# Regrouped S5 kernel-matrix and output matmuls by partition half, with the matching y store, and relocated waits around the expert FFN loops

A Trainium2 kernel in raw Bass, reviewed for correctness before it was run.

## The reference

~~~python
import math
import jax, jax.numpy as jnp
from jax import lax
import numpy as np
D_MODEL = 1024
BATCH = 1
SEQ = 512
DEPTH = 2
D_MIX = D_MODEL
S5_WIDTH = D_MIX // 4
S5_GROUP = 16
S5_GROUPS = S5_WIDTH // S5_GROUP
S5_STATE = 64
CONV_WIDTH = D_MIX // 4
CONV_K = 3
HG_WIDTH = D_MIX // 2
HG_HEAD_DIM = 128
HG_HEADS = HG_WIDTH // HG_HEAD_DIM
HG_CHUNK = 64
IN_SPLITS = (S5_WIDTH, CONV_WIDTH, CONV_WIDTH, CONV_WIDTH, HG_WIDTH, HG_WIDTH, HG_WIDTH, HG_WIDTH)
D_IN = S5_WIDTH + 3 * CONV_WIDTH + 4 * HG_WIDTH
D_FF = (7 * D_MODEL) // 2
N_EXPERTS = 8
TOP_K = 2
MOE_BLOCK = 128
N_DENSE = (DEPTH + 1) // 2
N_MOE = DEPTH // 2
NORM_EPS = 1e-6
DT_MIN = 1e-3
DT_MAX = 1e-1
LB_FLOOR = 1e-30
kernel_name = "hybrid_s5_conv_hgrn2_moe"
F32 = jnp.float32
def rmsnorm(x, g):
    x32 = x.astype(F32)
    y = x32 * lax.rsqrt(jnp.mean(x32 * x32, axis=-1, keepdims=True) + NORM_EPS)
    return (y * g.astype(F32)).astype(x.dtype)
def split_cols(h):
    parts, off = [], 0
    for w in IN_SPLITS:
        parts.append(h[..., off:off + w])
        off += w
    return parts
def _diag_scan_op(e1, e2):
    a1, b1 = e1
    a2, b2 = e2
    return a1 * a2, a2 * b1 + b2
def s5_mixer(u, lam_re, lam_im, log_dt, b_re, b_im, c_re, c_im, d, w_glu):
    bsz, L, _ = u.shape
    ug = u.astype(F32).reshape(bsz, L, S5_GROUPS, S5_GROUP)
    lam = lax.complex(lam_re.astype(F32), lam_im.astype(F32))
    dt = jnp.exp(log_dt.astype(F32))[:, None]
    lam_bar = jnp.exp(lam * dt)
    b = lax.complex(b_re.astype(F32), b_im.astype(F32))
    b_bar = ((lam_bar - 1.0) / lam)[..., None] * b
    bu = jnp.einsum('gpc,blgc->blgp', b_bar, ug.astype(jnp.complex64))
    a = jnp.broadcast_to(lam_bar, bu.shape)
    _, states = lax.associative_scan(_diag_scan_op, (a, bu), axis=1)
    c = lax.complex(c_re.astype(F32), c_im.astype(F32))
    y = jnp.real(jnp.einsum('gcp,blgp->blgc', c, states)) + d.astype(F32).reshape(S5_GROUPS, S5_GROUP) * ug
    y = jax.nn.gelu(y.reshape(bsz, L, S5_WIDTH))
    return y * jax.nn.sigmoid(y @ w_glu.astype(F32))
def conv_mixer(gate_b, gate_c, v, conv_w):
    z = gate_c * v
    L = z.shape[1]
    zp = jnp.pad(z, ((0, 0), (CONV_K - 1, 0), (0, 0)))
    y = zp[:, 0:L] * conv_w[0]
    for k in range(1, CONV_K):
        y = y + zp[:, k:k + L] * conv_w[k]
    return gate_b * y
def hgrn2_mixer(q, f_pre, i_val, gate, lb, norm_g):
    bsz, L, _ = q.shape
    n_chunks = L // HG_CHUNK
    def heads(t):
        return t.astype(F32).reshape(bsz, n_chunks, HG_CHUNK, HG_HEADS, HG_HEAD_DIM).transpose(1, 0, 3, 2, 4)
    lbh = jnp.clip(lb.astype(F32), 0.0, 1.0 - 1e-6).reshape(HG_HEADS, 1, HG_HEAD_DIM)
    fp = heads(f_pre)
    log_f = jnp.logaddexp(jnp.log(jnp.maximum(lbh, LB_FLOOR)), jnp.log1p(-lbh) + jax.nn.log_sigmoid(fp))
    k = (1.0 - lbh) * jax.nn.sigmoid(-fp)
    qh = jax.nn.silu(heads(q))
    vh = heads(i_val)
    mask = jnp.tril(jnp.ones((HG_CHUNK, HG_CHUNK), dtype=bool))[:, :, None]
    def step(state, inp):
        qc, kc, vc, lfc = inp
        b = jnp.cumsum(lfc, axis=2)
        o_inter = jnp.einsum('bhtk,bhkv->bhtv', qc * jnp.exp(b), state)
        diff = b[:, :, :, None, :] - b[:, :, None, :, :]
        decay = jnp.where(mask, jnp.exp(jnp.where(mask, diff, 0.0)), 0.0)
        scores = jnp.einsum('bhtk,bhtsk,bhsk->bhts', qc, decay, kc)
        o = o_inter + jnp.einsum('bhts,bhsv->bhtv', scores, vc)
        b_last = b[:, :, -1:, :]
        state = jnp.exp(b_last[:, :, 0, :])[..., None] * state + jnp.einsum('bhsk,bhsv->bhkv', kc * jnp.exp(b_last - b), vc)
        return state, o
    s0 = jnp.zeros((bsz, HG_HEADS, HG_HEAD_DIM, HG_HEAD_DIM), F32)
    _, o = lax.scan(step, s0, (qh, k, vh, log_f))
    o = o.transpose(1, 0, 3, 2, 4).reshape(bsz, L, HG_HEADS, HG_HEAD_DIM)
    o = rmsnorm(o, norm_g.reshape(HG_HEADS, HG_HEAD_DIM)).reshape(bsz, L, HG_WIDTH)
    return o * jax.nn.silu(gate.astype(F32))
def swiglu(h, w1, w3, w2):
    return (jax.nn.silu(h @ w1) * (h @ w3)) @ w2
def moe_swiglu(h, router, w1, w3, w2):
    T = h.shape[0]
    logits = h.astype(F32) @ router.astype(F32)
    top_val, top_idx = lax.top_k(logits, TOP_K)
    gates = jax.nn.softmax(top_val, axis=-1)
    flat_e = top_idx.reshape(-1)
    flat_tok = jnp.arange(T * TOP_K, dtype=jnp.int32) // TOP_K
    flat_g = gates.reshape(-1)
    order = jnp.argsort(flat_e)
    se, stok, sg = flat_e[order], flat_tok[order], flat_g[order]
    counts = jnp.zeros((N_EXPERTS,), jnp.int32).at[flat_e].add(1)
    padded = (counts + MOE_BLOCK - 1) // MOE_BLOCK * MOE_BLOCK
    start = jnp.cumsum(counts) - counts
    pend = jnp.cumsum(padded)
    pstart = pend - padded
    dest = pstart[se] + jnp.arange(T * TOP_K, dtype=jnp.int32) - start[se]
    n_blk = -(-(T * TOP_K) // MOE_BLOCK) + N_EXPERTS
    slot_tok = jnp.full((n_blk * MOE_BLOCK,), T, jnp.int32).at[dest].set(stok)
    slot_g = jnp.zeros((n_blk * MOE_BLOCK,), F32).at[dest].set(sg)
    blk_e = jnp.clip(jnp.searchsorted(pend, jnp.arange(n_blk, dtype=jnp.int32) * MOE_BLOCK, side='right'), 0, N_EXPERTS - 1)
    xs = jnp.take(h, slot_tok, axis=0, mode='fill', fill_value=0).reshape(n_blk, MOE_BLOCK, -1)
    def run_block(args):
        xb, e = args
        return swiglu(xb, w1[e], w3[e], w2[e])
    yb = lax.map(run_block, (xs, blk_e)).reshape(n_blk * MOE_BLOCK, -1)
    yb = yb * slot_g[:, None].astype(yb.dtype)
    return jnp.zeros_like(h).at[slot_tok].add(yb, mode='drop')
def setup_inputs(seed: int = 0) -> dict:
    key = jax.random.key(seed)
    ks = jax.random.split(key, 32)
    def nrm(k, shape, scale):
        return jax.random.normal(k, shape, F32) * scale
    def gain(k, shape):
        return 1.0 + 0.02 * jax.random.normal(k, shape, F32)
    return {
        "x": nrm(ks[0], (BATCH, SEQ, D_MODEL), 1.0),
        "attn_norm": gain(ks[1], (DEPTH, D_MODEL)),
        "ffn_norm": gain(ks[2], (DEPTH, D_MODEL)),
        "final_norm": gain(ks[3], (D_MODEL,)),
        "w_in": nrm(ks[4], (DEPTH, D_MODEL, D_IN), D_MODEL ** -0.5),
        "w_out": nrm(ks[5], (DEPTH, D_MIX, D_MODEL), D_MIX ** -0.5),
        "s5_lambda_re": -0.5 + 0.01 * jax.random.normal(ks[6], (DEPTH, S5_GROUPS, S5_STATE), F32),
        "s5_lambda_im": jnp.pi * jnp.arange(S5_STATE, dtype=F32) + 0.01 * jax.random.normal(ks[7], (DEPTH, S5_GROUPS, S5_STATE), F32),
        "s5_log_dt": jax.random.uniform(ks[8], (DEPTH, S5_GROUPS), F32, minval=math.log(DT_MIN), maxval=math.log(DT_MAX)),
        "s5_b_re": nrm(ks[9], (DEPTH, S5_GROUPS, S5_STATE, S5_GROUP), (2 * S5_GROUP) ** -0.5),
        "s5_b_im": nrm(ks[10], (DEPTH, S5_GROUPS, S5_STATE, S5_GROUP), (2 * S5_GROUP) ** -0.5),
        "s5_c_re": nrm(ks[11], (DEPTH, S5_GROUPS, S5_GROUP, S5_STATE), S5_STATE ** -0.5),
        "s5_c_im": nrm(ks[12], (DEPTH, S5_GROUPS, S5_GROUP, S5_STATE), S5_STATE ** -0.5),
        "s5_d": nrm(ks[13], (DEPTH, S5_WIDTH), 1.0),
        "s5_glu": nrm(ks[14], (DEPTH, S5_WIDTH, S5_WIDTH), S5_WIDTH ** -0.5),
        "s5_out_norm": gain(ks[15], (DEPTH, S5_WIDTH)),
        "conv_w": nrm(ks[16], (DEPTH, CONV_K, CONV_WIDTH), CONV_K ** -0.5),
        "conv_out_norm": gain(ks[17], (DEPTH, CONV_WIDTH)),
        "hg_lower_bounds": nrm(ks[18], (DEPTH, HG_WIDTH), 0.1),
        "hg_out_norm": gain(ks[19], (DEPTH, HG_WIDTH)),
        "ffn_w1": nrm(ks[20], (N_DENSE, D_MODEL, D_FF), D_MODEL ** -0.5),
        "ffn_w3": nrm(ks[21], (N_DENSE, D_MODEL, D_FF), D_MODEL ** -0.5),
        "ffn_w2": nrm(ks[22], (N_DENSE, D_FF, D_MODEL), D_FF ** -0.5),
        "moe_router": nrm(ks[23], (N_MOE, D_MODEL, N_EXPERTS), D_MODEL ** -0.5),
        "moe_w1": nrm(ks[24], (N_MOE, N_EXPERTS, D_MODEL, D_FF), D_MODEL ** -0.5),
        "moe_w3": nrm(ks[25], (N_MOE, N_EXPERTS, D_MODEL, D_FF), D_MODEL ** -0.5),
        "moe_w2": nrm(ks[26], (N_MOE, N_EXPERTS, D_FF, D_MODEL), D_FF ** -0.5),
    }
def reference(x, attn_norm, ffn_norm, final_norm, w_in, w_out,
              s5_lambda_re, s5_lambda_im, s5_log_dt, s5_b_re, s5_b_im, s5_c_re, s5_c_im,
              s5_d, s5_glu, s5_out_norm, conv_w, conv_out_norm, hg_lower_bounds, hg_out_norm,
              ffn_w1, ffn_w3, ffn_w2, moe_router, moe_w1, moe_w3, moe_w2):
    lb_soft = jax.nn.softmax(hg_lower_bounds.astype(F32), axis=0)
    lb_all = jnp.cumsum(lb_soft, axis=0) - lb_soft[0]
    h = x
    bsz, L, _ = x.shape
    for l in range(DEPTH):
        hn = rmsnorm(h, attn_norm[l])
        u, cb, cc, cv, hq, hf, hi, hgate = split_cols(hn @ w_in[l])
        y_s5 = s5_mixer(u, s5_lambda_re[l], s5_lambda_im[l], s5_log_dt[l], s5_b_re[l], s5_b_im[l],
                        s5_c_re[l], s5_c_im[l], s5_d[l], s5_glu[l])
        y_s5 = rmsnorm(y_s5, s5_out_norm[l])
        y_conv = rmsnorm(conv_mixer(cb, cc, cv, conv_w[l]), conv_out_norm[l])
        y_hg = hgrn2_mixer(hq, hf, hi, hgate, lb_all[l], hg_out_norm[l])
        mix = jnp.concatenate([y_s5.astype(h.dtype), y_conv.astype(h.dtype), y_hg.astype(h.dtype)], axis=-1)
        h = h + mix @ w_out[l]
        hn = rmsnorm(h, ffn_norm[l])
        j = l // 2
        if l % 2 == 0:
            ff = swiglu(hn, ffn_w1[j], ffn_w3[j], ffn_w2[j])
        else:
            ff = moe_swiglu(hn.reshape(bsz * L, D_MODEL), moe_router[j], moe_w1[j], moe_w3[j], moe_w2[j]).reshape(bsz, L, D_MODEL)
        h = h + ff
    return rmsnorm(h, final_norm)
_drawn_inputs = setup_inputs
def setup_inputs(seed=0):
    import zlib
    import numpy as np
    out = dict(_drawn_inputs(seed))
    spreads = {}
    factors = {'final_norm': 27.186,
     's5_lambda_re': 200.0,
     'conv_out_norm': 3.462,
     'hg_lower_bounds': 19.255,
     'ffn_norm': 3.037,
     's5_lambda_im': 13.358,
     's5_log_dt': 30.424,
     's5_b_re': 14.315,
     's5_b_im': 26.198,
     's5_c_re': 16.143,
     's5_c_im': 11.549,
     's5_out_norm': 4.299,
     'hg_out_norm': 4.534}
    for name, (base, spread) in spreads.items():
        noise = np.random.default_rng([zlib.crc32(name.encode()), seed]).standard_normal(out[name].shape)
        drawn = base * np.exp(spread * noise) if base else spread * noise
        out[name] = __import__('jax').numpy.asarray(drawn.astype(out[name].dtype))
    for name, factor in factors.items():
        out[name] = (out[name] * factor).astype(out[name].dtype)
    return out
~~~

## The kernel before

This version failed with a data race:

~~~text
PsumBankConflict: PSUM bank conflict (core 0): PE WRITE(bank4) and the earlier PE WRITE(bank4) both use PSUM bank 4, partitions 0-31, and nothing orders them: the earlier instruction is PE instruction #90 and engine PE is only synchronized with PE instructions through #76. PSUM collision: two Tensor Engine matmuls from different row tiles (stationary operands at SBUF partitions 0 and 64, tiling mode 64x32) write the same PSUM bank quadrant (partitions 0-15 and 0-15) without ordering. The PE array runs different row tiles of one tiling mode concurrently; on trn2 this is NRT error 1004 (PSUM_COLLISION) at 4 or more fp32 columns per matmul and silently wrong sums at 1-2 columns. Order the two with a semaphore wait, or put them on different banks. (neuron-cc's scheduler fences such pairs, in a pass concourse does not run; Tile serializes the accesses to each PSUM bank.)
Prior Instruction I-647 :  PE Matmult out=[dt.float32@bank4_set:[[512, 16], [1, 128]]] in=[dt.float32@scr_set+11392:[[24200, 64], [1, 128]], dt.float32@bb_set+128:[[256, 64], [1, 16]]] start_tensor_calc=False stop_tensor_calc=True tile_size=(64, 32) tile_position=(0, 0) 
Current Instruction I-648 :  PE Matmult out=[dt.float32@bank4_set+128:[[512, 16], [1, 128]]] in=[dt.float32@scr_set+1559040:[[24200, 64], [1, 128]], dt.float32@bb_set+16384:[[256, 64], [1, 16]]] start_tensor_calc=True stop_tensor_calc=False tile_size=(64, 32) tile_position=(64, 0) 
~~~

Parts that the change does not touch are left out, as marked.

~~~python
from contextlib import ExitStack
import concourse.bass as bass
from concourse import mybir
P = 128
T = 512
D = 1024
DK = D // P
DEPTH = 2
S5_G, S5_C, S5_N = 16, 16, 64
S5_T = 8
S5_NC = T // S5_T
PAIRS = S5_G // 2
HEADS = 4
CH = 128
NCH = T // CH
LEVELS = [64, 32, 16, 8, 4, 2, 1]
FF = 3584
FT = FF // P
GJ = 7
NG = FT // GJ
E = 8
A_SLOTS, B_SLOTS = 7, 4
A_W, B_W = DK * P, 2 * DK * P
W2_W = 2 * GJ * P
EVACS = 28
EPS = 1e-6
WIDTHS = (128, 160, 208, 512)
ALU = mybir.AluOpType
ACT = mybir.ActivationFunctionType
AX_X = mybir.AxisListType.X
# ... lines 31 to 33 left out
PARAMS = [("attn_norm", DK), ("ffn_norm", DK), ("final_norm", DK), ("lam_re", PAIRS), ("lam_im", PAIRS),
# ... lines 35 to 37 left out
PCOL, NPAR = {}, 0
# ... lines 39 to 41 left out
CONSTS = [("ones", P), ("ident", P), ("before", P), ("tri8", 64), ("iota", T), ("scan", T), ("slot", 4), ("eps", 1),
          ("halfpi", 1)]
CCOL, NCON = {}, 0
# ... lines 45 to 47 left out
SEMS = """
# ... lines 49 to 63 left out
def build(nc, x, win, wout, w13a, w2a, w13e, w2e, par, glu, router, const, masks, out):
    u_dram = nc.dram_tensor("u_dram", (DEPTH, 2, P, S5_T, S5_NC), F32, kind="Internal").ap()
    y_dram = nc.dram_tensor("y_dram", (DEPTH, S5_G, S5_C, S5_T, S5_NC), F32, kind="Internal").ap()
    with ExitStack() as ctx:
        def sb(name, shape, dt=F32):
            return ctx.enter_context(nc.sbuf_tensor(name, shape, dt))
        S = {n: ctx.enter_context(nc.semaphore(n)) for n in SEMS}
        a_full = [ctx.enter_context(nc.semaphore(f"a_full{i}")) for i in range(A_SLOTS)]
        b_full = [ctx.enter_context(nc.semaphore(f"b_full{i}")) for i in range(B_SLOTS)]
        bank = [ctx.enter_context(nc.psum_tensor(f"bank{i}", [P, T], F32)) for i in range(8)]
        h = sb("h", [P, DK, T])
        xn = sb("xn", [P, DK, T])
        A = sb("A", [P, A_SLOTS, A_W])
        B = sb("B", [P, B_SLOTS, B_W])
# ... lines 78 to 88 left out
        C = lambda n: con[:, CCOL[n][0]:CCOL[n][1]]
        PR = lambda l, n: parm[:, l, PCOL[n][0]:PCOL[n][1]]
# ... lines 91 to 98 left out
        EB = [cut(14336, 2048), cut(16384, 2048)]
# ... lines 100 to 105 left out
        cp = [cut(10240 + i * CPn, CPn).rearrange("p (q s c) -> p q s c", q=PAIRS, s=S5_T + 1) for i in range(2)]
        Wst = EB[0].rearrange("p (q r s c) -> p q r s c", q=PAIRS, r=2, s=S5_T)
        Wtmp = EB[1][:, 0:CPn]
        Kst = EB[1].rearrange("p (g m) -> p g m", g=S5_G)
        us = EB[0][:, 0:1024].rearrange("p (j s n) -> p j s n", j=2, s=S5_T)
        U = EB[0][:, 1024:2048].rearrange("p (g n) -> p g n", g=S5_G)
        X = R5[:, 0:1024].rearrange("p (r q n) -> p r q n", r=2, q=PAIRS)
        t1 = EB[1][:, 0:1024].rearrange("p (r q n) -> p r q n", r=2, q=PAIRS)
        t2 = EB[1][:, 1024:2048].rearrange("p (r q n) -> p r q n", r=2, q=PAIRS)
        Ysb = EB[1][:, 0:1024].rearrange("p (g n) -> p g n", g=S5_G)
        ych = EB[0][:, 0:1024].rearrange("p (j s n) -> p j s n", j=2, s=S5_T)
        yg = EB[1][:, 1024:2048].rearrange("p (j t) -> p j t", j=2)
        ysg = EB[0][:, 1024:2048].rearrange("p (j t) -> p j t", j=2)
# ... lines 119 to 122 left out
        EV = [e.rearrange("p (h t) -> p h t", h=HEADS) for e in EB]
        PT = R3.rearrange("p (h t) -> p h t", h=HEADS)
# ... lines 125 to 132 left out
        yt = cut(0, 4096).rearrange("p (s d) -> p s d", s=4)
        ye = cut(5120, 4096).rearrange("p (m t) -> p m t", m=DK)
        xtok = cut(9216, 4096).rearrange("p (i d) -> p i d", i=4)
        sel = cut(13312, 2048).rearrange("p (i t) -> p i t", i=4)
        G = cut(15360, 2048).rearrange("p (s t) -> p s t", s=4)
# ... lines 138 to 161 left out
        def _(sp):
# ... lines 163 to 166 left out
            slot_tiles = [2, 4, 6, 8, 10, 12, 14, 16, 20, 24, 26, 28]
            def groups(l, w13_src, w2_src, gi, n):
                for i in range(2 * GJ):
                    sp.wait_ge(S["w13"], 2 * GJ * n + i + 1)
                    sp.dma_start(A[:, i % A_SLOTS, :], w13_src(gi, i)).then_inc(a_full[i % A_SLOTS], 16)
                for s in range(B_SLOTS):
                    if s == 0:
                        sp.wait_ge(S["wout"], DK * (l + 1))
                    sp.wait_ge(S["y_ready"], DK * n + 2 * s + 2)
                    sp.dma_start(B[:, s, 0:W2_W], w2_src(gi, s)).then_inc(b_full[s], 16)
            for l in range(DEPTH):
                for n in range(16):
                    if n >= B_SLOTS:
                        sp.wait_ge(S["proj_ready"], EVACS * l + slot_tiles[n - B_SLOTS])
                    elif l > 0:
                        sp.wait_ge(S["y_ready"], DK * NG + 2 * n + 2)
                    sp.dma_start(B[:, n % B_SLOTS, :], win[l, n] if n < 12 else wout[l, n - 12]
                                 ).then_inc(b_full[n % B_SLOTS], 16)
# ... lines 185 to 188 left out
                if l == 0:
                    with sp.Fori(0, NG) as gi:
                        groups(l, lambda a, i: w13a[bass.ds(a, 1), i].rearrange("a p c -> (a p) c"),
                               lambda a, s: w2a[bass.ds(a, 1), s].rearrange("a p c -> (a p) c"), gi, gi)
                else:
                    with sp.Fori(0, E * NG) as gi:
                        groups(l, lambda a, i: w13e[bass.ds(a, 1), i].rearrange("a p c -> (a p) c"),
                               lambda a, s: w2e[bass.ds(a, 1), s].rearrange("a p c -> (a p) c"), gi, gi + NG)
            for m in range(DK):
                sp.wait_ge(S["out_ready"], m + 1)
                sp.dma_start(out[m], sq[:, m, :]).then_inc(S["out_done"], 16)
            sp.wait_ge(S["out_done"], 16 * DK)
        @block.gpsimd
        def _(pool):
            link = chain(pool, S["pool"])
            for l in range(DEPTH):
                if l > 0:
                    pool.wait_ge(S["y_cnt"], 2 + DK * NG * l)
                    pool.wait_ge(S["squares"], DK * (2 * l + 1))
                link(nc.gpsimd.memset(R3, 0.0))
                pool.wait_ge(S["s5_k_evac"], 4 * (l + 1))
                for r in range(S5_T):
                    nc.gpsimd.dma_start(Tm[r * S5_C:(r + 1) * S5_C, :, (S5_T - 1 - r) * S5_C:P],
                                        Kst[0:S5_C, :, 0:(r + 1) * S5_C]).then_inc(S["s5_T_in"], 16)
                pool.wait_ge(S["s5_us"], l + 1)
                nc.gpsimd.dma_start(u_dram[l].rearrange("j p s n -> p j s n"), us).then_inc(S["s5_u_out"], 16)
                pool.wait_ge(S["s5_u_out"], 16 * (l + 1))
                for r in range(S5_T):
                    nc.gpsimd.dma_start(U[r * S5_C:(r + 1) * S5_C, :, :],
                                        u_dram[l, :, :, S5_T - 1 - r, :].rearrange("j (g c) n -> c (j g) n", c=S5_C)
                                        ).then_inc(S["s5_u_in"], 16)
                pool.wait_ge(S["s5_y_evac"], 2 * (l + 1))
                for t in range(S5_T):
                    nc.gpsimd.dma_start(y_dram[l, :, :, t, :].rearrange("g c n -> c g n"),
                                        Ysb[t * S5_C:(t + 1) * S5_C, :, :]).then_inc(S["s5_y_out"], 16)
                pool.wait_ge(S["s5_y_out"], 16 * S5_T * (l + 1))
                nc.gpsimd.dma_start(ych, y_dram[l].rearrange("(j g) c s n -> (g c) j s n", j=2)
                                    ).then_inc(S["s5_y_in"], 16)
        @block.tensor
        def _(pe):
            mm = nc.tensor.matmul
            def norm_sums(n):
                for kk in range(DK):
                    pe.wait_ge(S["squares"], DK * n + kk + 1)
                    i = mm(bank[4][:], ones, sq[:, kk, :], start=(kk == 0), stop=(kk == DK - 1))
                i.then_inc(S["sums"], 1)
            def projection(l, idx, n_slot, first, tok=None):
                if EVACS * l + idx >= 4:
                    pe.wait_ge(S["proj_evac"], EVACS * l + idx - 3)
                s = n_slot % B_SLOTS
                if first:
                    pe.wait_ge(b_full[s], 16 * (n_slot // B_SLOTS + 1 + 8 * l))
                return s
            def channel_tiles(l, idx, slots):
                for n_slot in slots:
                    for m in range(2):
                        s = projection(l, idx, n_slot, m == 0)
                        for kk in range(DK):
                            i = mm(bank[idx % 4][:], B[:, s, (m * DK + kk) * P:(m * DK + kk + 1) * P], xn[:, kk, :],
                                   start=(kk == 0), stop=(kk == DK - 1))
                        i.then_inc(S["proj_ready"], 1)
                        idx += 1
            def value_tiles(l, idx, slots):
                for n_slot in slots:
                    for c in range(NCH):
                        s = projection(l, idx, n_slot, c == 0)
                        wv = B[:, s, :].rearrange("p (m k c) -> p k m c", m=2, k=DK)
                        for kk in range(DK):
                            i = mm(bank[idx % 4][:, 0:256], xn[:, kk, c * P:(c + 1) * P], wv[:, kk],
                                   start=(kk == 0), stop=(kk == DK - 1))
                        i.then_inc(S["proj_ready"], 1)
                        idx += 1
            def s5_matrices(l):
                pe.wait_ge(S["s5_w"], l + 1)
                for pr in range(PAIRS):
                    for r in range(2):
                        n = 2 * pr + r
                        i = nc.tensor.transpose(bank[4 + n // 4][:, (n % 4) * P:(n % 4 + 1) * P],
                                                Wst[:, pr, r].rearrange("p s c -> p (s c)"), ident)
                        if n % 4 == 3:
                            i.then_inc(S["s5_wT"], 1)
                pe.wait_ge(S["s5_bc"], l + 1)
                for gg in range(S5_G):
                    a, pr = 64 * (gg % 2), gg // 2
                    if gg % 4 == 0:
                        pe.wait_ge(S["s5_wT_evac"], 4 * l + gg // 4 + 1)
                    o = bank[4 + gg // 4][0:S5_C, (gg % 4) * P:(gg % 4 + 1) * P]
                    for r in range(2):
                        i = mm(o, bb[a:a + 64, r, pr, :], cp[r][a:a + 64, pr, 0:S5_T, :].rearrange("p s c -> p (s c)"),
                               start=(r == 0), stop=(r == 1))
                    if gg % 4 == 3:
                        i.then_inc(S["s5_k"], 1)
            def s5_in(l):
                pe.wait_ge(S["s5_k_evac"], 4 * (l + 1))
                pe.wait_ge(S["s5_u_in"], 16 * S5_T * (l + 1))
                for r in range(2):
                    for gg in range(S5_G):
                        a, pr = 64 * (gg % 2), gg // 2
                        i = mm(bank[4 + r][a:a + 64, pr * S5_NC:(pr + 1) * S5_NC], Bst[:, pr, r, a:a + 64],
                               U[:, gg, :], start=True, stop=True)
                i.then_inc(S["s5_v"], 1)
            def s5_out(l):
                pe.wait_ge(S["s5_T_in"], 16 * S5_T * (l + 1))
                pe.wait_ge(S["s5_x"], l + 1)
                for gg in range(S5_G):
                    a, pr = 64 * (gg % 2), gg // 2
                    o = bank[6 + gg // 8]
                    c0 = (gg % 8) * S5_NC
                    mm(o[:, c0:c0 + S5_NC], Tm[:, gg, :], U[:, gg, :], start=True, stop=False)
                    for r in range(2):
                        i = mm(o[:, c0 + 1:c0 + S5_NC],
                               cp[r][a:a + 64, pr, 1:S5_T + 1, :].rearrange("p s c -> p (s c)"),
                               X[a:a + 64, r, pr, 0:S5_NC - 1], start=False, stop=(r == 1))
                    if gg % 8 == 7:
                        i.then_inc(S["s5_y"], 1)
            def s5_glu(l):
                pe.wait_ge(S["s5_gelu"], l + 1)
                for m in range(2):
                    for kk in range(2):
                        i = mm(bank[4 + m][:], glu_sb[:, l, kk, m * P:(m + 1) * P], yg[:, kk, :],
                               start=(kk == 0), stop=(kk == 1))
                i.then_inc(S["s5_glu"], 1)
            def s5_norm(l):
                pe.wait_ge(S["s5_sq"], l + 1)
                for m in range(2):
                    i = mm(bank[6][:], ones, sq2[:, m, :], start=(m == 0), stop=(m == 1))
                i.then_inc(S["s5_ssq"], 1)
            def conv_norm(l):
                pe.wait_ge(S["conv_sq_in"], l + 1)
                for m in range(2):
                    i = mm(bank[7][:], ones, ucv[:, 4 + m, :], start=(m == 0), stop=(m == 1))
                i.then_inc(S["conv_ssq"], 1)
            def hgrn(l):
                n_lv = len(LEVELS)
                for li in range(n_lv + 1):
                    if li < n_lv:
                        pe.wait_ge(S["b_mul"], n_lv * l + li + 1)
                    for hh in range(HEADS):
# ... lines 327 to 329 left out
                        for c in range(NCH):
                            lhs = EV[li % 2][:, hh, c * CH:(c + 1) * CH] if li < n_lv else k[:, hh, c * CH:(c + 1) * CH]
                            rhs = lhs if li < n_lv else q[:, hh, c * CH:(c + 1) * CH]
                            i = mm(bank[hh + 4 * (li % 2)][:, c * CH:(c + 1) * CH], lhs, rhs, start=True, stop=True)
                        i.then_inc(S["score"], 1)
                pe.wait_ge(S["tail_mul"], 2 * l + 2)
# ... lines 336 to 341 left out
                for c in range(NCH - 1):
                    pe.wait_ge(S["kdT_evac"], NCH * l + c + 1)
                    for hh in range(HEADS):
                        i = mm(bank[4 + c][:, hh * P:(hh + 1) * P], kdT[:, c, hh, :], v[:, c, hh * P:(hh + 1) * P],
                               start=True, stop=True)
                    i.then_inc(S["kv"], 1)
                for hh in range(HEADS):
                    for c in range(NCH):
                        if c > 0 and hh == 0:
                            pe.wait_ge(S["states"], 3 * l + c)
                        o = bank[hh][:, c * CH:(c + 1) * CH]
                        i = mm(o, v[:, c, hh * P:(hh + 1) * P], PT[:, hh, c * CH:(c + 1) * CH],
                               start=True, stop=(c == 0))
                        if c > 0:
                            i = mm(o, St[:, c - 1, hh * P:(hh + 1) * P], EV[0][:, hh, c * CH:(c + 1) * CH],
                                   start=False, stop=True)
                    i.then_inc(S["head_o"], 1)
                pe.wait_ge(S["kdT_evac"], NCH * (l + 1))
                for hh in range(HEADS):
                    pe.wait_ge(S["head_sq"], HEADS * l + hh + 1)
                    mm(bank[4 + hh][:], ones, hsq[:, hh % 2, :], start=True, stop=True).then_inc(S["head_ssq"], 1)
            def out_projection(l):
                for m in range(DK):
                    s = (m // 2) % B_SLOTS
                    if m == 0:
                        pe.wait_ge(S["mix_ready"], 6 * (l + 1))
                    if m % 2 == 0:
                        pe.wait_ge(b_full[s], 16 * (4 + 8 * l))
                    if m >= 2:
                        pe.wait_ge(S["y_added"], DK * l + m - 1)
                    for kk in range(DK):
                        i = mm(bank[m % 2][:], B[:, s, ((m % 2) * DK + kk) * P:((m % 2) * DK + kk + 1) * P],
                               xn[:, kk, :], start=(kk == 0), stop=(kk == DK - 1))
                    i.then_inc(S["wout"], 1)
            PAIR = [0, 1, 0, 1, 0, 1, 2]
            LAST = [-3, -2, 0, 1, 2, 3, -1]
            def ffn_group(n, first_use, W):
                for j in range(GJ):
                    b = 2 * PAIR[j]
                    pe.wait_ge(S["g_cnt"], GJ * n + (GJ + LAST[j] if LAST[j] >= 0 else GJ + LAST[j]) + 1)
                    for w in range(2):
                        i_a = 2 * j + w
                        pe.wait_ge(a_full[i_a % A_SLOTS], 32 * n + 16 * (i_a // A_SLOTS + 1))
                        for kk in range(DK):
                            i = mm(bank[b + w][:, 0:W], A[:, i_a % A_SLOTS, kk * P:(kk + 1) * P], xn[:, kk, 0:W],
                                   start=(kk == 0), stop=(kk == DK - 1))
                        i.then_inc(S["w13"], 1)
                for m in range(DK):
                    s = m // 2
                    if m % 2 == 0:
                        pe.wait_ge(b_full[s], 16 * n + 16 * (first_use + 1))
                    pe.wait_ge(S["y_cnt"], DK * n + m + 1)
                    for j in range(GJ):
                        if m == 0:
                            pe.wait_ge(S["g_cnt"], GJ * n + GJ + j + 1)
                        i = mm(bank[6 + m % 2][:, 0:W], B[:, s, ((m % 2) * GJ + j) * P:((m % 2) * GJ + j + 1) * P],
                               g[:, j, 0:W], start=(j == 0), stop=(j == GJ - 1))
                    i.then_inc(S["y_ready"], 1)
            def route():
                for i4 in range(4):
                    for kk in range(DK):
                        i = mm(bank[0][:, i4 * E:(i4 + 1) * E], xn[:, kk, i4 * P:(i4 + 1) * P], rt_sb[:, kk, :],
                               start=(kk == 0), stop=(kk == DK - 1))
                i.then_inc(S["logits"], 1)
# ... lines 406 to 415 left out
                for i4 in range(4):
                    for j4 in range(i4 + 1):
                        mm(bank[1][:, i4 * E:(i4 + 1) * E], C("before") if j4 == i4 else ones, selm[:, j4, :],
                           start=(j4 == 0), stop=(j4 == i4))
                for j4 in range(4):
                    i = mm(bank[1][:, 4 * E:5 * E], ones, selm[:, j4, :], start=(j4 == 0), stop=(j4 == 3))
                i.then_inc(S["posT"], 1)
            def spread(e):
                pe.wait_ge(S["sel_pos"], e + 1)
                for r in range(2):
                    for i4 in range(4):
                        i = mm(bank[4 + r][:, i4 * P:(i4 + 1) * P],
                               posg[:, r, i4 * P:(i4 + 1) * P], ident, start=True, stop=True)
                i.then_inc(S["bc"], 1)
            def expert(e, W):
                pe.wait_ge(S["sel_ready"], e + 1)
                for m in range(DK):
                    if m >= 2:
                        pe.wait_ge(S["gather_evac"], DK * e + m - 1)
                    for i4 in range(4):
                        i = mm(bank[m % 2][:, 0:W], xtok[:, i4, m * P:(m + 1) * P], sel[:, i4, 0:W],
                               start=(i4 == 0), stop=(i4 == 3))
                    i.then_inc(S["gather"], 1)
                pe.wait_ge(S["gather_evac"], DK * e + DK)
                with pe.Fori(0, NG) as gi:
                    ffn_group(e * NG + gi + NG, 12 - NG, W)
                pe.wait_ge(S["y_cnt"], DK * NG * e + DK * 2 * NG + 2)
                tiles = [(s, min(P, W - s * P)) for s in range((W + P - 1) // P)]
                for s, rows in tiles:
                    for half in range(2):
                        n = 2 * s + half
                        if n >= 4:
                            pe.wait_ge(S["yT_evac"], 8 * e + n - 3)
                        for c in range(4):
                            i = nc.tensor.transpose(bank[n % 4][0:rows, c * P:(c + 1) * P],
                                                    ye[:, 4 * half + c, s * P:s * P + rows], ident)
                        i.then_inc(S["yT"], 9 - 2 * len(tiles) if n == 2 * len(tiles) - 1 else 1)
                pe.wait_ge(S["yT_evac"], 8 * e + 8)
                pe.wait_ge(S["G_ready"], e + 1)
                for m in range(DK):
                    if m >= 2:
                        pe.wait_ge(S["scatter_added"], DK * e + m - 1)
                    for s, rows in tiles:
                        i = mm(bank[4 + m % 2][:], yt[0:rows, s, m * P:(m + 1) * P], G[0:rows, s, :],
                               start=(s == 0), stop=(s == len(tiles) - 1))
                    i.then_inc(S["scatter"], 1)
# ... lines 462 to 465 left out
            for l in range(DEPTH):
# ... lines 467 to 491 left out
                if l == 0:
                    with pe.Fori(0, NG) as gi:
                        ffn_group(gi, 4, T)
                else:
                    route()
# ... lines 497 to 513 left out
        def _(act):
            fn = nc.scalar.activation
            link = chain(act, S["act"])
            def norm_rstd(s_wait, n, ps, dst, width, s_done):
                act.wait_ge(S[s_wait], n)
                link(fn(dst, ps, ACT.Ln, bias=eps, scale=1.0 / width))
                fn(dst, dst, ACT.Exp, scale=-0.5).then_inc(S[s_done], 1)
            def evac(l, idx, dst, func=ACT.Copy, cols=T, inc=True, scale=1.0):
                act.wait_ge(S["proj_ready"], EVACS * l + idx + 1)
                i = fn(dst, bank[idx % 4][:, 0:cols], func, scale=scale)
                if inc:
                    i.then_inc(S["proj_evac"], 1)
            def mixers(l):
# ... lines 527 to 541 left out
                for i in range(4):
                    act.wait_ge(S["s5_k"], 4 * l + i + 1)
                    if i == 0:
                        act.wait_ge(S["s5_bc"], l + 1)
                    fn(Kst[0:S5_C].rearrange("p g m -> p (g m)")[:, i * T:(i + 1) * T], bank[4 + i][0:S5_C, :],
                       ACT.Copy).then_inc(S["s5_k_evac"], 1)
                for i in range(4):
                    evac(l, 8 + i, f[:, i, :], ACT.Sigmoid, inc=False)
                    evac(l, 8 + i, k[:, i, :], ACT.Sigmoid, scale=-1.0)
                for i in range(4):
# ... lines 552 to 594 left out
            SIL = [0, 1, 0, 1, 0, 1, 2]
            LAST = [-3, -2, 0, 1, 2, 3, -1]
# ... lines 597 to 617 left out
            with act.Fori(0, E) as e:
                act.wait_ge(S["bc"], e + 1)
                for m in range(DK):
                    act.wait_ge(S["gather"], DK * e + m + 1)
                    fn(xn[:, m, :], bank[m % 2][:], ACT.Copy).then_inc(S["gather_evac"], 1)
                with act.Fori(0, NG) as gi:
                    ffn_silu(e * NG + gi + NG)
# ... lines 625 to 630 left out
        def _(dve):
            V = nc.vector
            link = chain(dve, S["dve"])
            tt, ts, stt = V.tensor_tensor, V.tensor_scalar, V.scalar_tensor_tensor
            MUL, ADD, SUB = ALU.mult, ALU.add, ALU.subtract
# ... lines 636 to 763 left out
            def s5_scan(l):
                dve.wait_ge(S["s5_v"], l + 1)
                dve.wait_ge(S["s5_T_in"], 16 * S5_T * (l + 1))
                for r in range(2):
                    i = V.tensor_copy(X[:, r].rearrange("p q n -> p (q n)"), bank[4 + r][:])
# ... lines 769 to 773 left out
                while d < S5_NC:
# ... lines 775 to 785 left out
                    d *= 2
                    if d < S5_NC:
                        link(i)
                        tt(a(2), a(0), a(0), MUL)
                        tt(a(3), a(1), a(1), MUL)
                        link(tt(a(4), a(0), a(1), MUL))
                        tt(a(0), a(2), a(3), SUB)
                        link(ts(a(1), a(4), 2.0, None, MUL))
                    else:
                        i.then_inc(S["s5_x"], 1)
            def s5_tail(l):
                dve.wait_ge(S["s5_y_in"], 16 * (l + 1))
                for j in range(2):
                    i = stt(yg[:, j, :].rearrange("p (n s) -> p n s", s=S5_T),
                            ucv[:, j, :].rearrange("p (n s) -> p n s", s=S5_T), PR(l, "s5_d")[:, j:j + 1],
                            ych[:, j].rearrange("p s n -> p n s"), MUL, ADD)
                    if j == 0:
# ... lines 803 to 820 left out
            def hgrn(l):
                TINY = 2.0 ** -60
                for hh in range(HEADS):
                    ts(f[:, hh, :], f[:, hh, :], oml[:, hh:hh + 1], lbm[:, hh:hh + 1], MUL, ADD)
                    i = ts(k[:, hh, :], k[:, hh, :], oml[:, hh:hh + 1], None, MUL)
                link(i)
                link(ts(EV[0], f, 1.0 / TINY, 1.0, MUL, ALU.min))
                ts(f, f, TINY, None, ALU.max).then_inc(S["f_in"], 1)
                link(V.memset(R3, 0.0))
                dve.wait_ge(S["f_ln"], l + 1)
# ... lines 831 to 852 left out
                for li in range(n_lv):
# ... lines 854 to 860 left out
                    if li >= 1:
                        dve.wait_ge(S["score_used"], (n_lv + 1) * HEADS * l + HEADS * (li - 1)) if li > 1 or l else None
                        use_scores(li - 1)
                dve.wait_ge(S["score"], (n_lv + 1) * HEADS * l + HEADS * (n_lv - 1))
# ... lines 865 to 886 left out
                            St[:, c - 1, :].rearrange("p (h d) -> p h d", h=HEADS),
                            dec[:, :, c:c + 1].to_broadcast([P, HEADS, P]), MUL))
                    tt(St[:, c, :], St[:, c, :], bank[4 + c][:], ADD).then_inc(S["states"], 1)
                for hh in range(HEADS):
                    dve.wait_ge(S["head_rstd"], HEADS * l + hh + 1)
                    link(tt(htmp, bank[hh][:], hrs[:, hh % 2, :], MUL))
                    stt(xn[:, 4 + hh, :], htmp, PR(l, "hg_norm")[:, hh:hh + 1], gate[:, hh, :], MUL, MUL
                        ).then_inc(S["mix_ready"], 1)
                    dve.wait_ge(S["mix_ready"], 6 * l + 3 + hh)
            def add_out(l):
                for m in range(DK):
                    dve.wait_ge(S["wout"], DK * l + m + 1)
                    tt(h[:, m, :], h[:, m, :], bank[m % 2][:], ADD).then_inc(S["y_added"], 1)
                dve.wait_ge(S["y_added"], DK * (l + 1))
            SIL = [0, 1, 0, 1, 0, 1, 2]
            def ffn_products(n, acc):
                for j in range(GJ):
                    dve.wait_ge(S["silu"], GJ * n + j + 1)
                    dve.wait_ge(S["w13"], 2 * GJ * n + A_SLOTS + 2 * j + 2)
                    tt(g[:, j, :], sil[:, SIL[j], :], bank[2 * SIL[j] + 1][:], MUL).then_inc(S["g_cnt"], 1)
                for m in range(DK):
                    dve.wait_ge(S["y_ready"], DK * n + DK + m + 1)
                    dve.wait_ge(S["y_cnt"], DK * n + 2)
                    tt(acc[:, m, :], acc[:, m, :], bank[6 + m % 2][:], ADD).then_inc(S["y_cnt"], 1)
            def route():
                dve.wait_ge(S["logits"], 1)
                link(V.tensor_copy(lg.rearrange("p i e -> p (i e)"), bank[0][:, 0:4 * E]))
                for i4 in range(4):
                    mine = lg[:, i4, :].unsqueeze(2).to_broadcast([P, E, E])
                    other = lg[:, i4, :].unsqueeze(1).to_broadcast([P, E, E])
                    tt(cmp3[:, i4], other, mine, ALU.is_gt)
# ... lines 918 to 923 left out
                link(V.tensor_reduce(rank.rearrange("p i e -> p (i e)"), cmp3.rearrange("p i e f -> p (i e) f"),
                                     AX_X, ADD))
                ts(first, rank, 0.5, None, ALU.is_lt)
                link(ts(selm, rank, 1.5, None, ALU.is_lt))
                link(tt(second, selm, first, SUB))
                V.nop().then_inc(S["route_d"], 1)
# ... lines 930 to 934 left out
                dve.wait_ge(S["route_exp"], 2)
                link(ts(w1st, w2nd, 1.0, None, ADD))
                link(V.reciprocal(w1st, w1st))
                link(tt(w2nd, w2nd, w1st, MUL))
# ... lines 939 to 942 left out
                dve.wait_ge(S["posT"], 1)
                link(ts(rtmp.rearrange("p i e -> p (i e)"), bank[1][:, 0:4 * E], 1.0, None, ADD))
                link(tt(rtmp, rtmp, selm, MUL))
                link(ts(posm, rtmp, 1.0, None, SUB))
                link(V.tensor_copy(cnt_i[:], bank[1][:, 4 * E:5 * E]))
                V.nop().then_inc(S["counts_ready"], 1)
            def expert_lists(e, lk):
                for i4 in range(4):
                    ts(posg[:, 0, i4 * P:(i4 + 1) * P], ones, posm[:, i4, bass.ds(e, 1)], None, MUL)
                    i = ts(posg[:, 1, i4 * P:(i4 + 1) * P], ones, gatem[:, i4, bass.ds(e, 1)], None, MUL)
                i.then_inc(S["sel_pos"], 1)
                for i4 in range(4):
                    i = ts(sel[:, i4, :], C("iota"), posm[:, i4, bass.ds(e, 1)], None, ALU.is_equal)
                i.then_inc(S["sel_ready"], 1)
                V.memset(ye, 0.0).then_inc(S["sel_w"], 1)
                dve.wait_ge(S["bc"], e + 1)
                V.tensor_copy(posg[:, 0, :], bank[4][:]).then_inc(S["pos_bc"], 1)
                dve.wait_ge(S["pos_bc"], e + 1)
                for s in range(4):
                    i = stt(G[:, s, :], posg[:, 0, :], C("slot")[:, s:s + 1], bank[5][:], ALU.is_equal, MUL)
                i.then_inc(S["G_ready"], 1)
                dve.wait_ge(S["sel_w"], e + 1)
                dve.wait_ge(S["G_ready"], e + 1)
            dve.wait_ge(S["const_in"], 16)
            V.nop().then_inc(S["g_cnt"], GJ)
            V.nop().then_inc(S["y_cnt"], 2)
            for l in range(DEPTH):
                if l == 0:
                    dve.wait_ge(S["par_in"], 16)
                norm_of_h(2 * l, PR(l, "attn_norm"), xn, "xn_ready")
                dve.wait_ge(S["xn_ready"], DK * (2 * l + 1))
                s5_discretise(l)
                hgrn_bounds(l)
                conv(l)
                s5_rows(l)
                s5_scan(l)
                s5_tail(l)
                if l == 0:
                    dve.wait_ge(S["glu_in"], 48)
                hgrn(l)
                add_out(l)
                norm_of_h(2 * l + 1, PR(l, "ffn_norm"), xn, "xn_ready")
                if l == 0:
                    with dve.Fori(0, NG) as gi:
                        ffn_products(gi, h)
                    dve.wait_ge(S["y_cnt"], DK * NG + 2)
                else:
                    route()
                    with dve.Fori(0, E) as e:
                        expert_lists(e, link)
                        with dve.Fori(0, NG) as gi:
                            ffn_products(e * NG + gi + NG, ye)
                        for m in range(DK):
                            dve.wait_ge(S["scatter"], DK * e + m + 1)
                            tt(h[:, m, :], h[:, m, :], bank[4 + m % 2][:], ADD).then_inc(S["scatter_added"], 1)
                        dve.wait_ge(S["scatter_added"], DK * e + DK)
            norm_of_h(2 * DEPTH, PR(0, "final_norm"), sq, "out_ready")
def _layouts(i):
    import numpy as np
    f = np.float32
    o = {}
    o["x"] = i["x"][0].T.reshape(DK, P, T)
    w = i["w_in"].reshape(DEPTH, DK, P, 24, P)
    order = list(range(0, 8)) + list(range(12, 16)) + list(range(8, 12)) + list(range(16, 24))
    o["win"] = w[:, :, :, order, :].transpose(0, 3, 2, 1, 4).reshape(DEPTH, 12, 2, P, A_W).transpose(0, 1, 3, 2, 4)
    o["win"] = o["win"].reshape(DEPTH, 12, P, B_W)
    w = i["w_out"].reshape(DEPTH, DK, P, 4, 2, P)
    o["wout"] = w.transpose(0, 3, 2, 4, 1, 5).reshape(DEPTH, 4, P, B_W)
    def ffn(w1, w3, w2):
        n = w1.shape[0]
        both = np.stack([w1, w3], 1).reshape(n, 2, DK, P, NG, GJ, P)
        w13 = both.transpose(0, 4, 5, 1, 3, 2, 6).reshape(n * NG, 2 * GJ, P, A_W)
        w2 = w2.reshape(n, NG, GJ, P, B_SLOTS, 2, P).transpose(0, 1, 4, 3, 5, 2, 6).reshape(n * NG, B_SLOTS, P, W2_W)
        return w13, w2
    o["w13a"], o["w2a"] = ffn(i["ffn_w1"], i["ffn_w3"], i["ffn_w2"])
# ... lines 1018 to 1020 left out
    def states(a):
        a = a.reshape((PAIRS, 2 * S5_N) + a.shape[2:])
        return np.moveaxis(a, 0, 1).reshape(P, -1)
    rows = []
    for l in range(DEPTH):
        c = lambda a: states(a.transpose(0, 2, 1))
        parts = dict(
            attn_norm=tiles(i["attn_norm"][l]), ffn_norm=tiles(i["ffn_norm"][l]), final_norm=tiles(i["final_norm"]),
            lam_re=states(i["s5_lambda_re"][l]), lam_im=states(i["s5_lambda_im"][l]),
            log_dt=states(np.broadcast_to(i["s5_log_dt"][l][:, None], (S5_G, S5_N))),
            b_re=states(i["s5_b_re"][l]), b_im=states(i["s5_b_im"][l]),
            c_re=c(i["s5_c_re"][l]), c_im=c(i["s5_c_im"][l]),
# ... lines 1033 to 1040 left out
def _constants():
# ... lines 1042 to 1044 left out
    e = np.arange(E)
    c = dict(ones=np.ones((P, P)), ident=np.eye(P), before=(p[:, None] < p[None, :]),
             tri8=np.broadcast_to((e[None, :] < e[:, None]).reshape(1, 64), (P, 64)),
             iota=np.broadcast_to(t, (P, T)), scan=np.broadcast_to(t % CH != 0, (P, T)),
             slot=p[:, None] + P * np.arange(4)[None, :], eps=np.full((P, 1), EPS), halfpi=np.full((P, 1), np.pi / 2))
    const = np.concatenate([c[n].astype(np.float32) for n, _ in CONSTS], 1)
    s, q = p[:, None], p[None, :]
    ms = [(s // (2 * m) == q // (2 * m)) & (s % (2 * m) < m) & (q % (2 * m) >= m) for m in LEVELS] + [s == q]
    return np.ascontiguousarray(const), np.ascontiguousarray(np.stack(ms, 1).astype(np.uint8))
def kernel(**inputs):
# ... lines 1055 to 1057 left out
    from concourse.bass_utils import run_bass_kernel_spmd
    nc = bacc.Bacc("TRN2", target_bir_lowering=False, num_devices=1)
    arrays = _layouts({k: np.asarray(v) for k, v in inputs.items()})
    arrays["const"], arrays["masks"] = _constants()
    names = ["x", "win", "wout", "w13a", "w2a", "w13e", "w2e", "par", "glu", "router", "const", "masks"]
    args = [nc.dram_tensor("in_" + n, arrays[n].shape, mb.dt.from_np(arrays[n].dtype), kind="ExternalInput").ap()
            for n in names]
    out = nc.dram_tensor("out", (DK, P, T), mb.dt.float32, kind="ExternalOutput").ap()
# ... lines 1066 to 1070 left out
~~~

## The change

The S5 matmuls that contract over 64 partitions are reordered so that all groups in one PSUM bank take their stationary operand from the same partition half. Slot `gg` now stands for group `2 * (gg % PAIRS) + gg // PAIRS`. `s5_out` picks the matching `U` column block, and the store to `y_dram` undoes the permutation with two DMAs per time step. In the expert loop, the PE wait on `gather_evac` and the DVE wait on `sel_w` move into the FFN loop bodies, and a DVE wait on its own `G_ready` is dropped.

~~~diff
--- before.py
+++ after.py
@@ -218,11 +218,13 @@
                                         u_dram[l, :, :, S5_T - 1 - r, :].rearrange("j (g c) n -> c (j g) n", c=S5_C)
                                         ).then_inc(S["s5_u_in"], 16)
                 pool.wait_ge(S["s5_y_evac"], 2 * (l + 1))
                 for t in range(S5_T):
-                    nc.gpsimd.dma_start(y_dram[l, :, :, t, :].rearrange("g c n -> c g n"),
-                                        Ysb[t * S5_C:(t + 1) * S5_C, :, :]).then_inc(S["s5_y_out"], 16)
-                pool.wait_ge(S["s5_y_out"], 16 * S5_T * (l + 1))
+                    for w in range(2):
+                        nc.gpsimd.dma_start(
+                            y_dram[l, :, :, t, :].rearrange("(q w) c n -> w c q n", w=2)[w],
+                            Ysb[t * S5_C:(t + 1) * S5_C, w * PAIRS:(w + 1) * PAIRS, :]).then_inc(S["s5_y_out"], 16)
+                pool.wait_ge(S["s5_y_out"], 2 * 16 * S5_T * (l + 1))
                 nc.gpsimd.dma_start(ych, y_dram[l].rearrange("(j g) c s n -> (g c) j s n", j=2)
                                     ).then_inc(S["s5_y_in"], 16)
         @block.tensor
         def _(pe):
@@ -268,9 +270,9 @@
                         if n % 4 == 3:
                             i.then_inc(S["s5_wT"], 1)
                 pe.wait_ge(S["s5_bc"], l + 1)
                 for gg in range(S5_G):
-                    a, pr = 64 * (gg % 2), gg // 2
+                    a, pr = 64 * (gg // PAIRS), gg % PAIRS
                     if gg % 4 == 0:
                         pe.wait_ge(S["s5_wT_evac"], 4 * l + gg // 4 + 1)
                     o = bank[4 + gg // 4][0:S5_C, (gg % 4) * P:(gg % 4 + 1) * P]
                     for r in range(2):
@@ -290,12 +292,12 @@
             def s5_out(l):
                 pe.wait_ge(S["s5_T_in"], 16 * S5_T * (l + 1))
                 pe.wait_ge(S["s5_x"], l + 1)
                 for gg in range(S5_G):
-                    a, pr = 64 * (gg % 2), gg // 2
-                    o = bank[6 + gg // 8]
-                    c0 = (gg % 8) * S5_NC
-                    mm(o[:, c0:c0 + S5_NC], Tm[:, gg, :], U[:, gg, :], start=True, stop=False)
+                    a, pr = 64 * (gg // PAIRS), gg % PAIRS
+                    o = bank[6 + gg // PAIRS]
+                    c0 = pr * S5_NC
+                    mm(o[:, c0:c0 + S5_NC], Tm[:, gg, :], U[:, 2 * pr + gg // PAIRS, :], start=True, stop=False)
                     for r in range(2):
                         i = mm(o[:, c0 + 1:c0 + S5_NC],
                                cp[r][a:a + 64, pr, 1:S5_T + 1, :].rearrange("p s c -> p (s c)"),
                                X[a:a + 64, r, pr, 0:S5_NC - 1], start=False, stop=(r == 1))
@@ -374,9 +376,11 @@
                                xn[:, kk, :], start=(kk == 0), stop=(kk == DK - 1))
                     i.then_inc(S["wout"], 1)
             PAIR = [0, 1, 0, 1, 0, 1, 2]
             LAST = [-3, -2, 0, 1, 2, 3, -1]
-            def ffn_group(n, first_use, W):
+            def ffn_group(n, first_use, W, e=None):
+                if e is not None:
+                    pe.wait_ge(S["gather_evac"], DK * e + DK)
                 for j in range(GJ):
                     b = 2 * PAIR[j]
                     pe.wait_ge(S["g_cnt"], GJ * n + (GJ + LAST[j] if LAST[j] >= 0 else GJ + LAST[j]) + 1)
                     for w in range(2):
@@ -435,11 +439,10 @@
                     for i4 in range(4):
                         i = mm(bank[m % 2][:, 0:W], xtok[:, i4, m * P:(m + 1) * P], sel[:, i4, 0:W],
                                start=(i4 == 0), stop=(i4 == 3))
                     i.then_inc(S["gather"], 1)
-                pe.wait_ge(S["gather_evac"], DK * e + DK)
                 with pe.Fori(0, NG) as gi:
-                    ffn_group(e * NG + gi + NG, 12 - NG, W)
+                    ffn_group(e * NG + gi + NG, 12 - NG, W, e)
                 pe.wait_ge(S["y_cnt"], DK * NG * e + DK * 2 * NG + 2)
                 tiles = [(s, min(P, W - s * P)) for s in range((W + P - 1) // P)]
                 for s, rows in tiles:
                     for half in range(2):
@@ -898,9 +901,11 @@
                     dve.wait_ge(S["wout"], DK * l + m + 1)
                     tt(h[:, m, :], h[:, m, :], bank[m % 2][:], ADD).then_inc(S["y_added"], 1)
                 dve.wait_ge(S["y_added"], DK * (l + 1))
             SIL = [0, 1, 0, 1, 0, 1, 2]
-            def ffn_products(n, acc):
+            def ffn_products(n, acc, e=None):
+                if e is not None:
+                    dve.wait_ge(S["sel_w"], e + 1)
                 for j in range(GJ):
                     dve.wait_ge(S["silu"], GJ * n + j + 1)
                     dve.wait_ge(S["w13"], 2 * GJ * n + A_SLOTS + 2 * j + 2)
                     tt(g[:, j, :], sil[:, SIL[j], :], bank[2 * SIL[j] + 1][:], MUL).then_inc(S["g_cnt"], 1)
@@ -960,10 +965,8 @@
                 dve.wait_ge(S["pos_bc"], e + 1)
                 for s in range(4):
                     i = stt(G[:, s, :], posg[:, 0, :], C("slot")[:, s:s + 1], bank[5][:], ALU.is_equal, MUL)
                 i.then_inc(S["G_ready"], 1)
-                dve.wait_ge(S["sel_w"], e + 1)
-                dve.wait_ge(S["G_ready"], e + 1)
             dve.wait_ge(S["const_in"], 16)
             V.nop().then_inc(S["g_cnt"], GJ)
             V.nop().then_inc(S["y_cnt"], 2)
             for l in range(DEPTH):
@@ -990,9 +993,9 @@
                     route()
                     with dve.Fori(0, E) as e:
                         expert_lists(e, link)
                         with dve.Fori(0, NG) as gi:
-                            ffn_products(e * NG + gi + NG, ye)
+                            ffn_products(e * NG + gi + NG, ye, e)
                         for m in range(DK):
                             dve.wait_ge(S["scatter"], DK * e + m + 1)
                             tt(h[:, m, :], h[:, m, :], bank[4 + m % 2][:], ADD).then_inc(S["scatter_added"], 1)
                         dve.wait_ge(S["scatter_added"], DK * e + DK)
~~~

## The check

The check is the build for the chip, then a run in the instruction-level simulator with its race detector on. The run must end, and the outputs must be finite and agree with the reference within bounds. The ways it can end:

A. it passes
B. a data race: two accesses to the same memory (SBUF, PSUM or DRAM) that nothing orders, a PSUM bank conflict among them
C. a semaphore race: a wait that different increments can meet, or an increment or clear that is not ordered with a wait and can change what the wait sees
D. deadlock or hang: instructions wait on each other for ever, whether the build finds the cycle, the simulator stops, or the run times out
E. NaN or inf turns up in an output or on the way
F. wrong values: finite, but they differ from the reference by more than the check allows
G. a read of memory that was never written or still holds another tile's data, or an access out of bounds
H. the build refuses the kernel: no space, an operand or instruction that the hardware rules do not allow, or a check of the builder such as low-precision accumulation
I. the chip stops the program with an error

## The review, before the run

**Row tiles, `s5_matrices`.** The reported pair was groups 0 and 1 in bank 4, from partitions 0 and 64. Now `a = 64 * (gg // PAIRS)` and the bank is `4 + gg // 4`. Banks 4 and 5 see only a=0, and banks 6 and 7 only a=64, so no bank gets two row tiles of the 64x32 mode. The earlier transposes use all 128 rows and are fenced by `s5_wT_evac`.

**Row tiles, `s5_out`.** Bank 6 takes a=0 and bank 7 takes a=64. Each group mixes a K=128 `Tm` matmul with two K=64 matmuls into the same columns, with no wait between. In bank 7 these start at rows 0 and 64, but they belong to different tiling modes. The tool message and the Trainium skill's "PSUM — Partial Sum Buffer" page both limit the collision to row tiles of one tiling mode. This is the place of least trust, because the earlier run never reached it.

**Accumulation.** Each `start=True` clears the bits of the bank, but the groups run one after another, so no open sum is lost. Columns `c0+1` to `c0+63` have their bits set by the `Tm` matmul. Column `c0` gets only the `Tm` term, which is right for a zero initial state.

**`s5_in`, unchanged.** The stationary operand has all 128 rows. Halves 0 and 64 are column tiles on disjoint partitions, so they are safe.

**Permutation.** `states()` puts group g at partition `64*(g%2)` of pair `g//2`, so (a, pr) means group `2*pr + a/64`. `Kst` and `Tm` carry slot order, since the evacuation and the `Tm` DMAs copy all slots in order. `U` stays in true order and is indexed `2 * pr + gg // PAIRS`. `X` and `cp` use (a, pr). These agree.

**`y_dram`.** The pattern `"(q w) c n -> w c q n"` gives g = 2q+w. The source is `Ysb` slots `w * PAIRS` to `(w+1) * PAIRS`. Both sides are 16 x 8 x 64, and the 16 DMAs cover every element once.

**`s5_y_out`.** Per layer it gains 2 x 8 x 16 = 256, and the wait asks for `2 * 16 * S5_T * (l + 1)` = 256, then 512. Only the full count is awaited in the visible code. DVE and later users of `EB[1]` are ordered through `s5_y_in`.

**`gather_evac`.** `ffn_group` waits for 8e+8 before its first matmul into banks 0 and 1 and its first read of `xn`. Later trips find the value already met, and it never falls.

**`sel_w`.** The `ye` memset raises it once per expert. DVE waits for e+1 before adding into `ye`. The dense calls pass no `e` and skip both waits.

**Dropped `G_ready` wait on DVE.** PE still waits on it before scatter. The last reads at risk are those of bank 5 by the `G` instructions, against PE's j=6 matmuls into banks 4 and 5.
- The j=6 wait alone, g_cnt ≥ 7n+7, would not order them.
- j=5 comes first and needs 7n+11, which is the j=3 product of the same group. DVE issues that product after `expert_lists`, so the reads are ordered.
- Reuse of `posg` and `G` by the next expert follows the `scatter_added` and `scatter` waits.

**Other counts.**
- `b_full` in experts needs 16n+144. At n=4 that is 13 fills, after 12 earlier ones.
- The `y_cnt` total after expert e is 32e+66, as waited.
- `w13` slot reuse balances if the offset of 7 is posted in the omitted lines.

No cycle appears: every moved wait is met by work that precedes it.

**Numerics.** The arithmetic per group is unchanged. The scaled `s5_log_dt` makes dt nearly zero, so the S5 state terms almost vanish and no overflow is added. Columns beyond W read old finite bank contents and are not used.

**Remaining doubt.** The omitted lines could hold another unordered pair that the earlier stop concealed.

A 0.62, B 0.20, C 0.03, D 0.04, E 0.02, F 0.05, G 0.02, H 0.02, I 0.00

Forecast: A.

## The result

The version passed the check.

## Why

**Row tiles in `s5_matrices`.** The earlier run decides this point. It stopped on two matmuls with "stationary operands at SBUF partitions 0 and 64, tiling mode 64x32" in bank 4.

- The old line `a, pr = 64 * (gg % 2), gg // 2` alternated halves inside each bank.
- The new line `a, pr = 64 * (gg // PAIRS), gg % PAIRS`, with the bank at `4 + gg // 4`, gives slots 0 to 7 (banks 4 and 5) a=0 and slots 8 to 15 (banks 6 and 7) a=64.

The pass shows that this removed the reported conflict.

**Row tiles in `s5_out`.** The same split puts a=0 in bank 6 and a=64 in bank 7. Keeping the old alternation here would have mixed both 64-row tiles in each bank, close to the kind of pair already reported, though with a 128-row matmul between them (not run). The detector also accepted the 128-row `Tm` matmul in front of the 64-row ones.

**The y store.** Slot w·8+q holds group 2q+w. The DMA pairs `Ysb[..., w * PAIRS:(w + 1) * PAIRS, :]` with `"(q w) c n -> w c q n"`, so `y_dram` is back in true order. Sixteen DMAs add 256 per layer, and the wait asks for 256, then 512. Had it stayed at 128·(l+1), the `ych` load could have started with half the increments in, and in layer 1 before any new store had landed (not run).

**`gather_evac`.** Inside `expert`, the last gather wait is at m=7 and asks for 8e+6. Before PE's first FFN matmuls, the copies of chunks 6 and 7 out of banks 0 and 1 are covered, in the code shown, only by the moved wait for `DK * e + DK`, which precedes the first FFN matmul of every trip. Dropping it would have left those copies unordered with PE's use of `xn` and both banks (not run).

**Dropped `G_ready` wait on DVE.** PE still waits for `S["G_ready"]` before scatter. Bank 5 is next overwritten at j=6. The j=5 wait needs g_cnt ≥ 7n+11, which is the j=3 product of the same group, and DVE issues that after the `G` instructions. The j=6 wait, 7n+7, would not be enough alone.

**What the pass does not settle.** The printed inputs scale `s5_log_dt` by 30.424. Its largest possible value is about -70, so dt is at most about 4e-31. The input matrix `b_bar` is of that size times b, so, if the omitted discretisation follows the reference, `Kst`, `Tm`, `X` and therefore `ych` are far below anything the comparison could see beside the `s5_d` term. With inputs drawn this way, a wrong finite permutation, such as leaving `U[:, gg, :]`, would probably pass. The index agreement rests on reading the code. A missing half of the store is different, since it would leave DRAM unwritten.

No run isolates the moved waits, so whether moving them was needed is open, as is whether the in-loop `sel_w` wait is needed at all.

## On a chip

The Trainium skill's "PSUM — Partial Sum Buffer" page reports a measured collision for row tiles of one tiling mode, and it quotes AWS's broader statement that different row tiles cannot access one bank at the same time. A 128-row and a 64-row matmul writing bank 7 back to back with no wait is a case for which that page gives no measurement, so the simulator's acceptance does not settle it for a chip. How the S5 terms behave with a realistic dt is also untested by the inputs printed.

## The review in hindsight

The forecast was right, and the deciding step was counting which half each bank receives: "Banks 4 and 5 see only a=0, and banks 6 and 7 only a=64", followed by the same count for banks 6 and 7 in `s5_out`. It also found that the j=6 wait was too weak by itself and that j=5 closes the dropped `G_ready` wait, with the right numbers.

The main flaw concerns the value check. The review wrote that "The scaled `s5_log_dt` makes dt nearly zero, so the S5 state terms almost vanish" and used this only against overflow. The same fact makes the value check almost blind to the permutation, which is the main arithmetic risk of the change. The `Tm` path vanishes too, since its entries come from the same input matrix. The permutation trace was correct, but the review did not say that a pass would scarcely confirm it.

Its doubt about mixed tiling modes in bank 7 was fair. It went too far in saying that the skill page limits the collision to one tiling mode: that is the measured case, and the AWS rule quoted there has no such limit. The simulator accepted the pair.

## What to carry to other kernels

When matmuls contract over fewer than 128 partitions, list for each PSUM bank the start partitions of the stationary operands that write it, because row tiles of one tiling mode may run at the same time. If a reordering fixes that, follow the new slot order through every later tensor and find every place that must match or undo it, then recount the completion semaphore. Before taking a pass as proof of the layout, check that the test inputs give the permuted data a size the comparison can see.
